# A change to a kernel

A Trainium2 kernel in raw Bass. Each change is traced through the code before it is run; then its result is given, and at the end why.

## The inputs

From the reference program:

~~~python
D_MODEL = 1024
BATCH = 1
SEQ = 512
DEPTH = 1
GRID_W = 64
CTX_LEN = 256
N_MIXERS = 4
EPS = 1e-6
N_MOD = 6
FNET_GROUPS = 4
FNET_GROUP_DIM = D_MODEL // FNET_GROUPS
NA_HEADS = 16
NA_HEAD_DIM = D_MODEL // NA_HEADS
NA_WIN_ROWS = 8
NA_WIN_COLS = 16
SG_CHUNK = 128
SG_GROUPS = 4
SG_DIM = D_MODEL
SG_GROUP_DIM = SG_DIM // SG_GROUPS
ATT_HEADS = 16
ATT_KV_HEADS = 4
ATT_GROUP = ATT_HEADS // ATT_KV_HEADS
ATT_HEAD_DIM = D_MODEL // ATT_HEADS
ATT_Q_BLOCK = 128
ROPE_THETA = 10000.0
FFN_DIM = 2816
FFN_CONV = 3
CONV_WIDTH = D_MODEL
CONV_K = 3
RET_HEADS = 4
RET_QK_DIM = D_MODEL // RET_HEADS
RET_V_DIM = 2 * RET_QK_DIM
RET_QK = RET_HEADS * RET_QK_DIM
RET_V = RET_HEADS * RET_V_DIM
CHUNK = 128
ROPE_BASE = 10000.0
D_FF = -(-8 * D_MODEL // (3 * 256)) * 256
IN_SIZES = (CONV_WIDTH, CONV_WIDTH, CONV_WIDTH, RET_QK, RET_QK, RET_V, RET_V, D_MODEL, D_MODEL)
N_IN = sum(IN_SIZES)
_drawn_inputs = setup_inputs
def setup_inputs(seed=0):
    out = dict(first_inputs(seed))
    for name, value in second_inputs(seed + 1).items():
        if name != "x":
            out[name + "_2"] = value
    return out
def setup_inputs(seed=0):
    import zlib
    import numpy as np
    out = dict(_drawn_inputs(seed))
    spreads = {}
    factors = {'b_mod': 3.503,
     'g_norm_mix': 8.0,
     'g_norm_ffn': 6.199,
     'b_ffn_conv': 21.598,
     'g_ret_2': 3.775}
    for name, (base, spread) in spreads.items():
        noise = np.random.default_rng([zlib.crc32(name.encode()), seed]).standard_normal(out[name].shape)
        drawn = base * np.exp(spread * noise) if base else spread * noise
        out[name] = jnp.asarray(drawn.astype(out[name].dtype))
    for name, factor in factors.items():
        out[name] = (out[name] * factor).astype(out[name].dtype)
    return out
~~~

## The kernel

This version passes the check below. Parts that the changes do not touch are left out, as marked.

~~~python
from contextlib import ExitStack
import numpy as np
import concourse.bass as bass
from concourse import mybir
P = 128
D = 1024
T = 512
KT = D // P
TT = T // P
FF = 2816
FT = FF // P
GROUP = 256
# ... lines 13 to 17 left out
MOD_STEPS = 2
# ... lines 19 to 22 left out
QUAD = 4
DOWN = FT // 2
REL = T + (TT - 1) * P
FNET = 0
UP = [FNET + KT, 0]
# ... lines 28 to 31 left out
HEAD1 = HEAD0 + 2 * QT + VT + KT + VT
HEADP = 2 * QT + VT + VT + VT
ROUT = HEAD1 + (HEADS - 1) * HEADP
WO = ROUT + VT
# ... lines 36 to 41 stand in the diff
           ("g_norm_ffn", KT), ("g_final", KT),
           ("w_ffn_conv", 3 * FT), ("b_ffn_conv", FT), ("g_mix_2", KT), ("w_conv_2", 3 * KT),
           ("g_ret_2", HEADS * VT), ("g_ffn_2", KT), ("g_final_2", KT)]
AT, _n = {}, 0
# ... lines 46 to 49 left out
EARLY = AT["g_norm_ffn"]
S_XR, S_DFT, S_DFTD, S_U = 0, 8, 12, 14
# ... lines 52 to 65 left out
def build(nc, t, out):
    F32, F32R = mybir.dt.float32, mybir.dt.float32r
    ALU, ACT = mybir.AluOpType, mybir.ActivationFunctionType
    MUL, ADD, SUB = ALU.mult, ALU.add, ALU.subtract
    ds = bass.ds
    ctx = ExitStack()
    with ctx:
        def sb(name, shape, dt=F32):
            return ctx.enter_context(nc.sbuf_tensor(name, shape, dt))
        def sem(name):
            return ctx.enter_context(nc.semaphore(name))
        res = sb("res", [P, KT, T])
        act_hi, act_lo = sb("act_hi", [P, KT, T], F32R), sb("act_lo", [P, KT, T], F32R)
        wide_hi, wide_lo = sb("wide_hi", [P, FT, T], F32R), sb("wide_lo", [P, FT, T], F32R)
# ... lines 80 to 82 left out
        tmp = sb("tmp", [P, 7, T])
# ... lines 84 to 87 left out
        mod = sb("mod", [P, 6 * KT])
        gain_ffn, gain_12 = sb("gain_ffn", [P, KT]), sb("gain_12", [P, KT])
        small = sb("small", [P, 8, TT])
        eps, eps_squared, zero = sb("eps", [P, 1]), sb("eps_squared", [P, 1]), sb("zero", [P, 1])
        ones = sb("ones", [P, P])
        eps_ones = sb("eps_ones", [P, P])
        ps = ctx.enter_context(nc.psum_tensor("ps", [P, 8, T], F32))
        early = tmp[:, 4, :]
        dec, silu_c, gain_mix, shift_dc, udc = (early[:, EARLY + 8 * i:EARLY + 8 * (i + 1)] for i in range(5))
# ... lines 97 to 112 left out
        def f32(ap):
            return ap.bitcast(F32)
# ... lines 115 to 121 left out
        def mod_loaded(c, k):
# ... lines 123 to 125 left out
            before = [b for b in range(c) if any(mod_place(b, j) == at for j in range(KT))]
# ... lines 127 to 130 left out
        x_loaded = [sem(f"x_loaded{i}") for i in range(TT)]
        early_loaded, dft_loaded, dftd_loaded, cols_loaded, dec_loaded = sem("early_loaded"), sem("dft_loaded"), sem("dftd_loaded"), sem("cols_loaded"), sem("dec_loaded")
        rope_loaded, xt_loaded, rel_loaded = sem("rope_loaded"), sem("xt_loaded"), sem("rel_loaded")
        modw_loaded = [sem(f"modw_loaded{i}") for i in range(MOD_LOADS)]
        modw_res_loaded = [sem(f"modw_res_loaded{i}") for i in range(MOD_LOADS // 2)]
        raw_loaded = [sem(f"raw_loaded{i}") for i in range(RAW)]
        dft_hi_made, dft_split = sem("dft_hi_made"), sem("dft_split")
        hi_made, split_done, panel_used = sem("hi_made"), sem("split_done"), sem("panel_used")
        consts_set = sem("consts_set")
        chain, act_chain = sem("chain"), sem("act_chain")
        silu_c_made, x_squared, x_std, x_rstd = sem("silu_c_made"), sem("x_squared"), sem("x_std"), sem("x_rstd")
        xr_hi_made, xr_made = sem("xr_hi_made"), sem("xr_made")
        lg_exp, lg_made = sem("lg_exp"), sem("lg_made")
# ... lines 144 to 150 stand in the diff
            [sem(f"{n}{i}") for i in range(4)]
            for n in ("res_squared", "squares_added", "norm_summed", "norm_std", "norm_rstd"))
        normed, norm_hi_made, act_ready = sem("normed"), *(
            [sem(f"{n}{i}") for i in range(3)] for n in ("norm_hi_made", "act_ready"))
        up_done, conv_step, silu_made, prod_made, prod_hi_made, wide_ready = (
            [sem(f"{n}{f}") for f in range(2)]
            for n in ("up_done", "conv_step", "silu_made", "prod_made", "prod_hi_made", "wide_ready"))
        dn_done, dn_free = [sem("dn_done0"), sem("dn_done1")], [sem("dn_free0"), sem("dn_free1")]
        mix_done, mix_step, mix_free, mix_hi_made, mix_ready = (
            sem(n) for n in ("mix_done", "mix_step", "mix_free", "mix_hi_made", "mix_ready"))
        gate_done, gate_scaled, gate_free = sem("gate_done"), sem("gate_scaled"), sem("gate_free")
        decay_args, decay_made = sem("decay_args"), sem("decay_made")
        qk_done, rot_step, rot_made, rot_hi_made, rot_ready = (
            sem(n) for n in ("qk_done", "rot_step", "rot_made", "rot_hi_made", "rot_ready"))
        v_done, v_summed, v_mean, v_hi_made, v_ready = (sem(n) for n in ("v_done", "v_summed", "v_mean", "v_hi_made", "v_ready"))
        s_done, s_decayed, s_hi_made, s_ready = (sem(n) for n in ("s_done", "s_decayed", "s_hi_made", "s_ready"))
        mid_done, mid_free, mid_added = sem("mid_done"), sem("mid_free"), sem("mid_added")
        o_done, o_squared, o_added, o_summed, o_std, o_rstd = (
            sem(n) for n in ("o_done", "o_squared", "o_added", "o_summed", "o_std", "o_rstd"))
        gsw_done, gsw_scaled, gsw_silu, o_gated, ret_made, ret_hi_made, ret_ready = (
            sem(n) for n in ("gsw_done", "gsw_scaled", "gsw_silu", "o_gated", "ret_made", "ret_hi_made", "ret_ready"))
        merge_hi_made, merge_ready = sem("merge_hi_made"), sem("merge_ready")
        wo_done, wo_free = sem("wo_done"), sem("wo_free")
        out_gained, out_made, out_made_pool = (
            [sem(f"{n}{i}") for i in range(2)] for n in ("out_gained", "out_made", "out_made_pool"))
        out_stored = sem("out_stored")
        block = ctx.enter_context(nc.Block())
        @block.sync
        def _(sp):
# ... lines 180 to 182 left out
            w_in = view(t["w_in_2"], KT)
            w_out_r = t["w_r_out_2"].rearrange("(h k p) n -> p h k n", h=HEADS, k=VT)
            def panel(p, slot, src, blocks, first=False):
                if not first:
# ... lines 187 to 194 stand in the diff
                        sp.wait_ge(xr_hi_made, TT)
                    before = [(b, j) for b in range(c) for j in range(KT) if at is not None and mod_place(b, j) == at]
                    if before:
                        b, j = before[-1]
                        sp.wait_ge(mod_step, b * KT + j + MOD_STEPS)
                    sp.dma_start(mod_weights(c, k, MOD_STEPS), view(t["w_mod"], KT)[:, k:k + MOD_STEPS, c * D:(c + 1) * D]
                                 ).then_inc(mod_loaded(c, k)[0], 16)
            w_fnet = view(t["w_fnet_out"], KT)
            def fnet_panel(m):
                panel(FNET + m, m % RAW, w_fnet[:, :, m * P:(m + 1) * P], KT, first=m < RAW)
# ... lines 205 to 209 left out
            mod_chunk(0)
            mod_chunk(1)
            sp.dma_start(raw[:, 2, :].rearrange("p (k n) -> p k n", k=2), view(t["dft_features"], 2)).then_inc(dftd_loaded, 16)
            sp.wait_ge(dft_split, 2)
            fnet_panel(0)
            fnet_panel(1)
            mod_chunk(2)
            sp.dma_start(cols[:, :], t["columns"][:, EARLY:]).then_inc(cols_loaded, 16)
            sp.dma_start(dec, t["decays"]).then_inc(dec_loaded, 16)
            sp.wait_ge(mod_step, KT + KT // 2)
            sp.dma_start(res[:, :, :], view(t["x_t"], KT)).then_inc(xt_loaded, 16)
# ... lines 221 to 231 stand in the diff
                base = UP[f] + PAIR * j
                slot = (UP[f] + PAIR * u) % RAW
                if f == 0:
                    g, v = w_up[:, :, ds(j * P, P)], w_up[:, :, ds(j * P + FF, P)]
# ... lines 236 to 301 left out
            for i in range(2):
                t_ = slice(i * HALF, (i + 1) * HALF)
                for m in (0, 1, 5, 2, 3, 6, 4, 7):
# ... lines 305 to 308 left out
                    sp.dma_start(out[m * P:(m + 1) * P, t_], gates[:, m, t_]).then_inc(out_stored, 16)
            sp.wait_ge(out_stored, 16 * 2 * KT)
        @block.gpsimd
        def _(pool):
            nc.gpsimd.memset(ones[:, :], 1.0).then_inc(consts_set, 1)
# ... lines 314 to 318 left out
            for n, (slots, s0) in enumerate((((0, 1), S_DFT), ((1, 2), S_DFT + 2), ((2, 3), S_DFTD))):
# ... lines 320 to 323 left out
                nc.gpsimd.tensor_scalar(dst_hi, src, 1.0, 0.0, MUL, ADD).then_inc(dft_hi_made, 1)
                pool.wait_ge(dft_hi_made, n + 1)
                nc.gpsimd.tensor_tensor(dst_lo, src, f32(dst_hi), SUB).then_inc(dft_split, 1)
            def split(p, slot, two, loads, first=False):
# ... lines 328 to 331 left out
                nc.gpsimd.tensor_scalar(w_hi[:, two, 1:], raw[:, slot, 1:], 1.0, 0.0, MUL, ADD).then_inc(hi_made, 1)
                pool.wait_ge(hi_made, p + 1)
                nc.gpsimd.tensor_tensor(w_lo[:, two, :], raw[:, slot, :], f32(w_hi[:, two, :]), SUB).then_inc(split_done, 1)
# ... lines 335 to 344 left out
            for i in range(2):
                t_ = slice(i * HALF, (i + 1) * HALF)
                for m in range(OUT_POOL, KT):
                    pool.wait_ge(out_gained[i], m + 1)
                    pool.wait_ge(norm_rstd[3], i + 1)
                    nc.gpsimd.tensor_tensor(gates[:, m, t_], gates[:, m, t_], tmp[:, 2, t_], MUL).then_inc(out_made_pool[i], 1)
        @block.tensor
        def _(pe):
            mm = nc.tensor.matmul
            def product(o, w, wl, a, al, start, stop, opens=False):
                ins = mm(o, w, a, start=start, stop=False)
                if opens:
                    ins.then_inc(panel_used, 1)
                mm(o, wl, a, start=False, stop=False)
# ... lines 359 to 365 stand in the diff
                    if ready:
# ... lines 367 to 372 stand in the diff
                    if tiles[0] == 0:
                        pe.wait_ge(xr_made, k + 1)
                    for m in tiles:
                        ins = product(ps[:, m % 7, :], xr_hi[:, k, m * P:(m + 1) * P], xr_lo[:, k, m * P:(m + 1) * P],
                                      wide_hi[:, S_DFT + k, :], wide_lo[:, S_DFT + k, :], k == 0, k == TT - 1)
                        if k == TT - 1:
                            ins.then_inc(u_done, 1)
            def mod_sums(c):
# ... lines 381 to 383 left out
                for u in range(KT):
                    ins = mm(ps[:, 7, c * KT + u:c * KT + u + 1], mod_acc(c)[:, u * P:(u + 1) * P], ones[:, 0:1],
# ... lines 386 to 390 left out
            dft_tokens([4])
            dft_tokens([5])
            dft_tokens([6])
            mod_sums(0)
# ... lines 395 to 400 stand in the diff
                if m < 3:
                    pe.wait_ge(u_made, 2 * m + 3)
                else:
                    pe.wait_ge(f_made, 3 * (m - 2))
                pe.wait_ge(u_made, m // 2 * 2 + 2)
                g, e = m // 2, m % 2
                for part, (c0, n) in enumerate(((0, half + 2), (half, half))):
                    for k in range(2):
                        sl = slice(part * GROUP + e * P, part * GROUP + (e + 1) * P)
                        ins = product(ps[:, 1 + 2 * (m % 3) + part, 0:n], wide_hi[:, S_DFTD + k, sl], wide_lo[:, S_DFTD + k, sl],
                                      wide_hi[:, S_U + 2 * g + k, c0:c0 + n], wide_lo[:, S_U + 2 * g + k, c0:c0 + n],
                                      k == 0, k == 1)
                ins.then_inc(f_done, 1)
            for m in range(KT - 1):
                if m == 1:
                    pe.wait_ge(f_made, 3 * KT)
                tile(ps[:, m, :], FNET + m, m % 2, act_hi, act_lo, (f_ready, 0) if m == 0 else None).then_inc(fnet_done, 1)
                if m in MOD_AFTER:
                    mod_sums(MOD_AFTER[m])
# ... lines 420 to 434 stand in the diff
                    mm(ps[:, banks[1], tokens], ones[:, :], tmp[:, 1, tokens], start=True, stop=False)
                    mm(ps[:, banks[1], tokens], eps_ones[:, :], tmp[:, 0, tokens], start=False, stop=True)
                mm(ps[:, banks[0], tokens], ones[:, :], tmp[:, 0, tokens], start=True, stop=True).then_inc(norm_summed[n], 1)
            def ffn_up(f):
                def pair(j, u):
                    if not isinstance(j, int):
                        pe.wait_ge(prod_made[f], j - 1)
                    for s in range(PAIR):
                        tile(ps[:, 2 * u + s, :], j * PAIR + UP[f] + s, s, act_hi, act_lo,
                             (act_ready[2], 0) if f == 1 and isinstance(j, int) and j + s == 0 else None).then_inc(up_done[f], 1)
# ... lines 445 to 459 left out
            def down_panel(f, q, k, two, p, order, start=False, stop=False, a0=None):
# ... lines 461 to 463 left out
                for n, (o, c) in enumerate(order):
                    a_hi, a_lo = (w[:, k * 2 + c, :] for w in (wide_hi, wide_lo))
                    ins = product(ps[:, 4 * q + o, :], *w_block(two, c * QUAD + o), a_hi, a_lo, start and c == 0, stop and c == 1,
                                  opens=n == 0)
                    if stop and c == 1:
                        ins.then_inc(dn_done[f], 1)
            def down_end(p0):
                pe.wait_ge(dn_free[1], QUAD)
                pe.wait_ge(split_done, p0 + 1)
                tiles = range(QUAD)
                order = ([(0, 0, o) for o in tiles] + [(1, 0, o) for o in tiles[:2]] + [(0, 1, o) for o in tiles] +
                         [(1, 0, o) for o in tiles[2:]] + [(1, 1, o) for o in tiles])
                for i, last, o in order:
                    t_ = halves[i]
                    if (i, last, o) == (0, 1, 0):
                        pe.wait_ge(split_done, p0 + 2)
                    for c in range(2):
                        k = 2 * (DOWN - 2 + last) + c
                        ins = product(ps[:, 4 * (1 - i) + o, t_], *w_block((p0 + last) % 2, c * QUAD + o),
                                      wide_hi[:, k, t_], wide_lo[:, k, t_], i == 1 and last == 0 and c == 0, last == 1 and c == 1,
# ... lines 484 to 490 stand in the diff
            def ffn_down(f):
                pe.wait_ge(prod_made[f], FT)
                by_c = [(o, c) for c in range(2) for o in range(QUAD)]
                by_o = [(o, c) for o in range(QUAD) for c in range(2)]
# ... lines 495 to 510 left out
            def conv_tiles(j, u, first=False):
                if not first:
                    pe.wait_ge(mix_free, j - 1)
                for s in range(3):
                    tile(ps[:, (3 + 3 * u + s) % 8, :], j * 3 + MIX + s, (u + s) % 2, act_hi, act_lo,
                         (act_ready[1], 0) if first and u + s == 0 else None).then_inc(mix_done, 1)
                    if first and u == 0 and s == 1:
                        norm(1, [1, 2])
            pe.wait_ge(dn_free[0], QUAD)
# ... lines 520 to 525 left out
            for g in range(4):
                tile(ps[:, 1 + g, :], GATE + g, g % 2, act_hi, act_lo).then_inc(gate_done, 1)
            with pe.Fori(1, 2 * KT // 4) as i:
                for u in range(4):
                    pe.wait_ge(gate_scaled, i * 4 + u - 3)
                    tile(ps[:, 1 + u, :], i * 4 + GATE + u, u % 2, act_hi, act_lo).then_inc(gate_done, 1)
# ... lines 532 to 536 left out
            def head_projections(h, base):
                for u in range(2 * QT):
                    if u == 2 * QT - 1 and not isinstance(h, int):
                        pe.wait_ge(ret_made, h * VT)
                    tile(ps[:, u, :], base + u, u % 2, act_hi, act_lo).then_inc(qk_done, 1)
# ... lines 542 to 572 left out
            def head_gate(h, base):
                pe.wait_ge(mid_free, h * KT + KT)
                for e in range(VT):
                    if e >= 2:
                        pe.wait_ge(gsw_scaled, h * VT + e - 1)
                    tile(ps[:, e % 2, :], base + e, e % 2, act_hi, act_lo).then_inc(gsw_done, 1)
                    if e == 0:
                        pe.wait_ge(o_added, h * (VT - 1) + VT - 1)
                        mm(ps[:, 2, :], ones[:, :], tmp[:, 5, :], start=True, stop=True).then_inc(o_summed, 1)
# ... lines 582 to 597 left out
            for m in range(KT):
# ... lines 599 to 602 left out
                tile(ps[:, m % 4, :], HEAD0 + 2 * QT + VT + m, m % 2, wide_hi[:, S_CONV:S_CONV + KT, :],
                     wide_lo[:, S_CONV:S_CONV + KT, :], (mix_ready, 0) if m == 0 else None).then_inc(mid_done, 1)
# ... lines 605 to 624 left out
        def _(act):
            do = nc.scalar.activation
            def hi_of(dst, src, made, **how):
                do(dst, src, ACT.Identity, **how).then_inc(made, 1)
            act.wait_ge(early_loaded, 16)
            do(silu_c, early_cols("c", 0, KT), ACT.Silu).then_inc(silu_c_made, 1)
            act.wait_ge(consts_set, 5)
            do(small[:, 6, 0:1], eps[:, :], ACT.Sqrt)
            def x_squares(a):
# ... lines 634 to 639 left out
                do(small[:, 1, a:a + 1], small[:, 0, a:a + 1], ACT.Sqrt, scale=1.0 / D, bias=eps[:, :]).then_inc(x_std, 1)
            def x_hi(a):
                act.wait_ge(x_rstd, a + 1)
                hi_of(xr_hi[:, a, :], x_tok[:, a, :], xr_hi_made, scale=small[:, 2, a:a + 1])
# ... lines 644 to 646 left out
            x_squares(2)
            x_hi(1)
            x_squares(3)
            x_hi(2)
# ... lines 651 to 659 stand in the diff
                hi_of(act_hi[:, m, :], tmp[:, 1 + 2 * (m % 2), :], f_hi_made)
            for m in range(KT):
                act.wait_ge(f_done, m + 1)
                if m >= 2:
                    act.wait_ge(f_made, 3 * (m - 1))
                do(tmp[:, 2 * (m % 2), 0:T // 2], ps[:, 2 + 2 * (m % 3), 0:T // 2], ACT.Identity).then_inc(f_q_copied, 1)
# ... lines 666 to 669 left out
            do(lgt[:, 0, :], dec, ACT.Abs).then_inc(act_chain, 1)
            act.wait_ge(act_chain, 1)
            do(lgt[:, 1, :], lgt[:, 0, :], ACT.Exp, scale=-1.0).then_inc(lg_exp, 1)
            def load_sqrt():
                do(small[:, 6, 0:1], eps[:, :], ACT.Sqrt)
            halves = [slice(i * HALF, (i + 1) * HALF) for i in range(2)]
            def square(n, m, tokens=slice(0, T), before=None):
                before = m - 1 if before is None else before
                if before > 0:
                    act.wait_ge(squares_added[n], before)
                do(tmp[:, 0 if m == 0 else 1, tokens], res[:, m, tokens], ACT.Square).then_inc(res_squared[n], 1)
            def square_both(m):
                if m >= 3:
                    act.wait_ge(squares_added[1], m - 2)
                s = 0 if m == 0 else 2 if m % 2 else 5
                do(tmp[:, s + 1, :], res[:, m, :], ACT.Square, scale=col("g_final", m))
                do(tmp[:, s, :], res[:, m, :], ACT.Square).then_inc(res_squared[1], 1)
            def gained_hi(n, m, gain):
                hi_of(act_hi[:, m, :], res[:, m, :], norm_hi_made[n], scale=gain)
            def std(n, dst, bank, tokens=slice(0, T), count=1):
                act.wait_ge(norm_summed[n], count)
                do(dst[:, tokens], ps[:, bank, tokens], ACT.Sqrt, scale=1.0 / D, bias=eps[:, :]).then_inc(norm_std[n], 1)
            def ffn_gate(f):
                def pair(j, u):
                    act.wait_ge(conv_step[f], j * 3 + 3 if f == 0 else j * 2 + 1)
                    do(tmp[:, 1, :], tmp[:, 0, :], ACT.Silu).then_inc(silu_made[f], 1)
                    act.wait_ge(prod_made[f], j + 1)
                    do(wide_hi[:, j, :], tmp[:, 2, :], ACT.Identity
# ... lines 698 to 701 left out
            load_sqrt()
            for m in range(KT - 1):
                act.wait_ge(fnet_free, m + 1)
                square(0, m)
# ... lines 706 to 716 stand in the diff
                act.wait_ge(dn_free[0], m + 1)
                gained_hi(1, m, gain_12[:, m:m + 1])
                if m < QUAD:
                    square_both(m)
            for m in range(QUAD, KT):
                square_both(m)
            act.wait_ge(norm_summed[1], 1)
            do(tmp[:, 4, :], ps[:, 2, :], ACT.Sqrt, scale=1.0 / D, bias=eps_squared[:, :]).then_inc(norm_std[1], 1)
            std(1, tmp[:, 6, :], 1)
# ... lines 726 to 736 left out
            def head(h):
                act.wait_ge(decay_args, h + 1)
                do(decay[:, :], decay[:, :], ACT.Exp).then_inc(decay_made, 1)
# ... lines 740 to 742 left out
                for a in range(TT):
                    act.wait_ge(v_done, h * TT + a + 1)
                    do(ps[:, 4 + a, :], ps[:, 4 + a, :], ACT.Identity, accum_out=small[:, 6, a:a + 1]).then_inc(v_summed, 1)
                act.wait_ge(v_summed, h * TT + TT)
                do(small[:, 7, :], small[:, 6, :], ACT.Identity, scale=-1.0 / V).then_inc(v_mean, 1)
# ... lines 748 to 753 left out
                for e in range(VT):
# ... lines 755 to 757 left out
                    do(tmp[:, 5 if e == 0 else 6, :], ps[:, 4 + e, :], ACT.Square).then_inc(o_squared, 1)
                def gate(e):
                    act.wait_ge(gsw_scaled, h * VT + e + 1)
                    do(tmp[:, e, :], tmp[:, e, :], ACT.Silu).then_inc(gsw_silu, 1)
# ... lines 762 to 766 left out
                do(tmp[:, 6, :], ps[:, 2, :], ACT.Sqrt, scale=1.0 / V, bias=eps[:, :]).then_inc(o_std, 1)
# ... lines 768 to 777 left out
            for m in range(KT):
                act.wait_ge(mid_added, (HEADS - 1) * KT + m + 1)
                hi_of(wide_hi[:, S_MERGE + m, :], gates[:, m, :], merge_hi_made)
            load_sqrt()
            for m in range(KT):
                act.wait_ge(wo_free, m + 1)
                gained_hi(2, m, col("g_ffn_2", m))
                square(2, m)
            std(2, tmp[:, 4, :], 4)
            ffn_gate(1)
# ... lines 788 to 807 stand in the diff
        @block.vector
        def _(dve):
            tt, ts, stt = nc.vector.tensor_tensor, nc.vector.tensor_scalar, nc.vector.scalar_tensor_tensor
            links = [0]
            def link(ins):
                links[0] += 1
                ins.then_inc(chain, 1)
                dve.wait_ge(chain, links[0])
            def lo_of(dst, src, hi, made, ready, n):
                dve.wait_ge(made, n)
                tt(dst, src, f32(hi), SUB).then_inc(ready, 1)
# ... lines 819 to 821 left out
            def x_lo(a):
                dve.wait_ge(x_rstd, a + 1)
                dve.wait_ge(xr_hi_made, a + 1)
                stt(out=xr_lo[:, a, :], in0=x_tok[:, a, :], scalar=small[:, 2, a:a + 1], in1=f32(xr_hi[:, a, :]),
                    op0=MUL, op1=SUB).then_inc(xr_made, 1)
# ... lines 827 to 834 left out
            def mod_chunk(c):
                if c == 2:
                    dve.wait_ge(mod_summed, 1)
                acc = mod_acc(c)
                for k in range(KT):
                    w = mod_weights(c, k)[:, 0, 0:D]
                    if k % MOD_STEPS == 0:
                        dve.wait_ge(*mod_loaded(c, k))
                    if k == 0:
                        ts(acc, w, silu_c[:, 0:1], None, MUL).then_inc(mod_step, 1)
                    else:
                        dve.wait_ge(mod_step, KT * c + k)
                        stt(out=acc, in0=w, scalar=silu_c[:, k:k + 1], in1=acc, op0=MUL, op1=ADD).then_inc(mod_step, 1)
            def mod_columns(c0, c1):
                s = slice(c0 * KT, c1 * KT)
                b = early_cols("b_mod", c0 * KT, (c1 - c0) * KT)
                dve.wait_ge(mod_summed, c1)
                tt(mod[:, s], ps[:, 7, s], b, ADD).then_inc(mod_read, 1)
                dve.wait_ge(mod_read, {2: 1, 3: 2, 5: 3, 6: 4}[c1])
            dve.wait_ge(silu_c_made, 1)
            mod_chunk(0)
            mod_chunk(1)
            mod_columns(0, 2)
            stt(out=gain_mix, in0=mod[:, KT:2 * KT], scalar=1.0, in1=early_cols("g_norm_mix", 0, KT),
                op0=ADD, op1=MUL).then_inc(u_scale_made, 1)
            ts(shift_dc, mod[:, 0:KT], float(T), None, MUL).then_inc(u_scale_made, 1)
            dve.wait_ge(u_scale_made, 2)
            dve.wait_ge(u_done, KT)
            dve.wait_ge(u0_copied, 1)
            nc.vector.tensor_copy(udc[:, 0:1], tmp[:, 0, 0:1])
            nc.vector.tensor_copy(udc[:, 1:7].rearrange("p (k o) -> p k o", o=1), ps[:, 1:7, 0:1])
            link(nc.vector.tensor_copy(udc[:, 7:8], ps[:, 0, 0:1]))
            link(tt(udc, udc, gain_mix, MUL))
# ... lines 868 to 876 stand in the diff
            for m in range(KT):
                even, odd, f = ps[:, 1 + 2 * (m % 3), :], tmp[:, 2 * (m % 2), :], tmp[:, 1 + 2 * (m % 2), :]
                if m >= 2:
                    dve.wait_ge(f_ready, m - 1)
                dve.wait_ge(f_q_copied, m + 1)
                tt(f[:, 1:half], even[:, 1:half], odd[:, 1:half], SUB).then_inc(f_made, 1)
                tt(f[:, T - 1:half:-1], even[:, 1:half], odd[:, 1:half], ADD).then_inc(f_made, 1)
                nc.vector.tensor_copy(f[:, 0:half + 1:half], even[:, 0:half + 1:half]).then_inc(f_made, 1)
            mod_chunk(2)
            dve.wait_ge(f_ready, KT)
            mod_chunk(3)
# ... lines 888 to 890 left out
            halves = [slice(i * HALF, (i + 1) * HALF) for i in range(2)]
            def add_squares(n, m, both=False, tokens=slice(0, T), squared=None, added=None):
                if m:
                    s = 1 if not both else 2 if m % 2 else 5
                    dve.wait_ge(res_squared[n], squared or m + 1)
                    if both:
                        tt(tmp[:, 1, :], tmp[:, 1, :], tmp[:, s + 1, :], ADD)
                    tt(tmp[:, 0, tokens], tmp[:, 0, tokens], tmp[:, s, tokens], ADD).then_inc(squares_added[n], 1)
                    dve.wait_ge(squares_added[n], added or m)
            def gained_lo(n, m, gain):
                dve.wait_ge(norm_hi_made[n], m + 1)
                stt(out=act_lo[:, m, :], in0=res[:, m, :], scalar=gain, in1=f32(act_hi[:, m, :]), op0=MUL, op1=SUB
                    ).then_inc(act_ready[n], 1)
            def rstd(n, std, count=1, tokens=slice(0, T)):
                dve.wait_ge(norm_std[n], count)
                nc.vector.reciprocal(std[:, tokens], std[:, tokens]).then_inc(norm_rstd[n], 1)
                dve.wait_ge(norm_rstd[n], count)
            dve.wait_ge(xt_loaded, 16)
            def fnet_residual(m, bank, tokens, n):
                dve.wait_ge(fnet_done, n)
                stt(out=res[:, m, tokens], in0=ps[:, bank, tokens], scalar=mod[:, 2 * KT + m:2 * KT + m + 1],
                    in1=res[:, m, tokens], op0=MUL, op1=ADD).then_inc(fnet_free, 1)
            for m in range(KT - 1):
                fnet_residual(m, m, slice(0, T), m + 1)
                if m:
                    add_squares(0, m - 1)
                if m == 2:
                    mod_chunk(4)
            add_squares(0, KT - 2)
# ... lines 920 to 927 stand in the diff
                    g, value = ps[:, 2 * u, :], ps[:, 2 * u + 1, :]
                    if f == 0:
                        w = [col("w_ffn_conv", j + FT * i) for i in range(3)]
                        c = tmp[:, 0, :]
                        ts(c, g, w[1], col("b_ffn_conv", j), MUL, ADD).then_inc(conv_step[f], 1)
                        dve.wait_ge(conv_step[f], j * 3 + 1)
                        stt(out=c[:, 1:T], in0=g[:, 0:T - 1], scalar=w[0], in1=c[:, 1:T], op0=MUL, op1=ADD).then_inc(conv_step[f], 1)
                        dve.wait_ge(conv_step[f], j * 3 + 2)
                        stt(out=c[:, 0:T - 1], in0=g[:, 1:T], scalar=w[2], in1=c[:, 0:T - 1], op0=MUL, op1=ADD).then_inc(conv_step[f], 1)
                        dve.wait_ge(up_done[f], j * 2 + 2)
                    else:
                        tt(tmp[:, 0, :], g, tmp[:, 4, :], MUL).then_inc(conv_step[f], 1)
                        dve.wait_ge(up_done[f], j * 2 + 2)
                        tt(tmp[:, 3, :], value, tmp[:, 4, :], MUL).then_inc(conv_step[f], 1)
# ... lines 942 to 944 left out
                    tt(tmp[:, 2, :], value, tmp[:, 1, :], MUL).then_inc(prod_made[f], 1)
                    hi, lo = (w[:, j, :] for w in (wide_hi, wide_lo))
                    lo_of(lo, tmp[:, 2, :], hi, prod_hi_made[f], wide_ready[f], j + 1)
                    dve.wait_ge(wide_ready[f], j + 1)
                with dve.Fori(0, FT // 2) as i:
# ... lines 950 to 966 stand in the diff
            mod_columns(5, 6)
            dve.wait_ge(lg_exp, 1)
            u, s, s2, p = (lgt[:, i, :] for i in (1, 2, 3, 4))
            link(ts(s, u, 2.0, None, ADD))
            link(nc.vector.reciprocal(s2, s))
            link(tt(s, u, s2, MUL))
            link(tt(s2, s, s, MUL))
            link(ts(p, s2, 1.0 / 17, None, MUL))
            for n in (15, 13, 11, 9, 7, 5, 3):
                link(stt(out=p, in0=p, scalar=1.0 / n, in1=s2, op0=ADD, op1=MUL))
            link(stt(out=p, in0=p, scalar=1.0, in1=s, op0=ADD, op1=MUL))
# ... lines 978 to 980 left out
            for m in range(KT):
                dve.wait_ge(dn_done[0], m + 1)
                stt(out=res[:, m, :], in0=ps[:, m, :], scalar=mod[:, 5 * KT + m:5 * KT + m + 1], in1=res[:, m, :],
                    op0=MUL, op1=ADD).then_inc(dn_free[0], 1)
# ... lines 985 to 995 left out
            with dve.Fori(0, KT // 2) as i:
                for u in range(2):
# ... lines 998 to 1002 left out
                    tt(x, xc, scale_squared, MUL).then_inc(mix_step, 1)
                    dve.wait_ge(mix_step, j * 6 + 1)
                    dve.wait_ge(mix_done, j * 3 + 3)
                    tt(g, gc, x, MUL).then_inc(mix_step, 1)
# ... lines 1007 to 1009 left out
                    stt(out=c[:, 1:T], in0=g[:, 0:T - 1], scalar=w[0], in1=c[:, 1:T], op0=MUL, op1=ADD).then_inc(mix_step, 1)
                    dve.wait_ge(mix_step, j * 6 + 4)
                    stt(out=c[:, 0:T - 1], in0=g[:, 1:T], scalar=w[2], in1=c[:, 0:T - 1], op0=MUL, op1=ADD).then_inc(mix_step, 1)
                    dve.wait_ge(mix_step, j * 6 + 5)
                    tt(x, gb, c, MUL).then_inc(mix_step, 1)
                    dve.wait_ge(mix_step, j * 6 + 6)
                    tt(tmp[:, 3, :], x, scale, MUL).then_inc(mix_free, 1)
# ... lines 1017 to 1024 left out
            def gate_scale(g, u):
# ... lines 1026 to 1028 left out
                tt(tmp[:, u, :], ps[:, 1 + u, :], scale, MUL).then_inc(gate_scaled, 1)
# ... lines 1030 to 1034 left out
            def head(h):
# ... lines 1036 to 1042 left out
                tt(decay[:, :], decay[:, :], tmp_wide, ADD).then_inc(decay_args, 1)
# ... lines 1044 to 1059 left out
                for a in range(TT):
                    dve.wait_ge(v_hi_made, h * TT + a + 1)
                    stt(out=wide_lo[:, S_V + a, :], in0=ps[:, 4 + a, :], scalar=small[:, 7, a:a + 1],
                        in1=f32(wide_hi[:, S_V + a, :]), op0=ADD, op1=SUB).then_inc(v_ready, 1)
# ... lines 1064 to 1075 left out
                if isinstance(h, int):
                    for m in range(KT):
                        dve.wait_ge(mid_done, m + 1)
                        tt(gates[:, m, :], ps[:, m % 4, :], gates[:, m, :], MUL).then_inc(mid_free, 1)
                else:
                    merge(h - 1)
                for e in range(1, VT):
                    dve.wait_ge(o_squared, h * VT + e + 1)
                    tt(tmp[:, 5, :], tmp[:, 5, :], tmp[:, 6, :], ADD).then_inc(o_added, 1)
                    dve.wait_ge(o_added, h * (VT - 1) + e)
                def gsw(e):
                    dve.wait_ge(gsw_done, h * VT + e + 1)
                    tt(tmp[:, e, :], ps[:, e % 2, :], scale, MUL).then_inc(gsw_scaled, 1)
# ... lines 1089 to 1092 left out
                def scaled(e):
                    dve.wait_ge(o_rstd, h + 1)
                    dve.wait_ge(o_gated, h * VT + e + 1)
                    tt(tmp[:, e, :], tmp[:, e, :], tmp[:, 6, :], MUL).then_inc(ret_made, 1)
# ... lines 1097 to 1116 left out
            def merge(h, last=False):
                dve.wait_ge(ret_ready, h * VT + VT)
                dve.wait_ge(s_ready, h * TT + (TT if last else 2 * TT))
                for m in range(KT):
# ... lines 1121 to 1123 left out
                    tt(tmp[:, m % 2, :], ps[:, m % 4, :], gates[:, KT + m, :], MUL).then_inc(mid_free, 1)
                    dve.wait_ge(mid_free, (h + 1) * KT + m + 1)
                    tt(gates[:, m, :], gates[:, m, :], tmp[:, m % 2, :], ADD).then_inc(mid_added, 1)
# ... lines 1127 to 1134 left out
            for s in range(2):
                ins = tt(rope[:, s, :], rope[:, s, :], scale, MUL)
            link(ins)
# ... lines 1138 to 1140 left out
            merge(HEADS - 1, last=True)
            dve.wait_ge(res_scaled, KT)
            for m in range(KT):
                dve.wait_ge(wo_done, m + 1)
                tt(res[:, m, :], ps[:, 4 + m % 4, :], res[:, m, :], ADD).then_inc(wo_free, 1)
                gained_lo(2, m, col("g_ffn_2", m))
# ... lines 1147 to 1171 stand in the diff
def kernel(**inputs):
    from concourse import bacc
    from concourse.bass_utils import run_bass_kernel_spmd
    F32 = mybir.dt.float32
# ... lines 1176 to 1181 left out
    arrays["x_t"] = np.ascontiguousarray(a["x"][0].T)
# ... lines 1183 to 1191 left out
~~~

## The check

Each version is built for the chip and then run in the instruction-level simulator with its race detector on. The run must end, and the outputs must be finite and agree with the reference within bounds. A version can fail by a data race, a semaphore race, a deadlock, NaN or inf, wrong values, a read of memory that it has not written, or a refusal by the build. The simulator fills memory that was never written with NaN and refuses most reads of bytes that still belong to an earlier tile.

## Change 1, to the kernel above

~~~diff
--- before.py
+++ after.py
@@ -36,6 +36,7 @@
 UP[1] = WO + KT
 DN[1] = UP[1] + PAIR * FT
 PANELS = DN[1] + 2 * DOWN
+NORMED = (3, 5, 6)
 HALF = T // 2
 XC, GB, GC, WQ, WK, WV, GSW, GA, GR = np.cumsum([0, D, D, D, D, D, 2 * D, 2 * D, D]).tolist()
 VECTORS = [("c", KT), ("b_mod", 6 * KT), ("g_norm_mix", KT),
@@ -144,7 +145,7 @@
         mod_step, mod_summed, mod_read, u_scale_made = (
             sem(n) for n in ("mod_step", "mod_summed", "mod_read", "u_scale_made"))
         res_scaled, keys_done, key_scale_made = sem("res_scaled"), sem("keys_done"), sem("key_scale_made")
-        u_done, u0_copied, u_hi_made, u_made = sem("u_done"), sem("u0_copied"), sem("u_hi_made"), sem("u_made")
+        u_done, u0_copied, udc_hi_made, udc_made, u_hi_made, u_made = sem("u_done"), sem("u0_copied"), sem("udc_hi_made"), sem("udc_made"), sem("u_hi_made"), sem("u_made")
         f_ready, f_done, f_q_copied, f_made, f_hi_made = sem("f_ready"), sem("f_done"), sem("f_q_copied"), sem("f_made"), sem("f_hi_made")
         fnet_done, fnet_free = sem("fnet_done"), sem("fnet_free")
         res_squared, squares_added, norm_summed, norm_std, norm_rstd = (
@@ -187,8 +188,8 @@
                     sp.wait_ge(split_done, p - RAW + 1)
                 dst = raw[:, slot, :].rearrange("p (k n) -> p k n", k=blocks)
                 sp.dma_start(dst, src).then_inc(raw_loaded[slot], 16)
-            def mod_chunk(c):
-                for k in range(0, KT, MOD_STEPS):
+            def mod_chunk(c, tiles=range(0, KT, MOD_STEPS)):
+                for k in tiles:
                     at = mod_place(c, k)
                     if at is None:
                         sp.wait_ge(xr_made, TT)
@@ -221,11 +222,12 @@
             sp.wait_ge(dft_split, 3)
             fnet_panel(2)
             fnet_panel(3)
-            mod_chunk(3)
+            mod_chunk(3, range(0, KT // 2, MOD_STEPS))
             fnet_panel(4)
+            mod_chunk(3, range(KT // 2, KT, MOD_STEPS))
             fnet_panel(5)
+            fnet_panel(6)
             mod_chunk(4)
-            fnet_panel(6)
             fnet_panel(7)
             sp.dma_start(rope[:, :, :], t["rope"].rearrange("s p n -> p s n")).then_inc(rope_loaded, 16)
             def up_panels(f, j, u):
@@ -359,7 +361,7 @@
                 return mm(o, w, al, start=False, stop=stop)
             def w_block(two, b, n=P):
                 return w_hi[:, two, b * n:(b + 1) * n], w_lo[:, two, b * n:(b + 1) * n]
-            def tile(o, p, two, a_hi, a_lo, ready=None, k=KT, part=0, parts=1, again=False):
+            def tile(o, p, two, a_hi, a_lo, ready=None, k=KT, part=0, parts=1, again=False, between=None):
                 if part == 0:
                     pe.wait_ge(split_done, p + 1)
                 for b in range(k):
@@ -367,6 +369,8 @@
                         pe.wait_ge(ready[0], ready[1] + b + 1)
                     ins = product(o, *w_block(two, parts * b + part), a_hi[:, b, :], a_lo[:, b, :], b == 0, b == k - 1,
                                   opens=not (isinstance(p, int) and p == 0) and part == 0 and b == 0 and not again)
+                    if between and b == k - 3:
+                        between()
                 return ins
             def dft_tokens(tiles):
                 for k in range(TT):
@@ -395,6 +399,7 @@
             pe.wait_ge(u0_copied, 1)
             dft_tokens([7])
             mod_sums(1)
+            pe.wait_ge(udc_made, 1)
             pe.wait_ge(dft_split, 3)
             half = T // 2
             for m in range(KT):
@@ -420,15 +425,16 @@
             pe.wait_ge(fnet_free, 2)
             halves = [slice(i * HALF, (i + 1) * HALF) for i in range(2)]
             m = KT - 1
+            def last_squares(i):
+                pe.wait_ge(res_squared[0], KT + i)
+                mm(ps[:, 4 + i, halves[i]], ones[:, :], tmp[:, 1, halves[i]], start=False, stop=True).then_inc(norm_summed[0], 1)
+            tile(ps[:, 0, halves[0]], FNET + m, m % 2, act_hi[:, :, halves[0]], act_lo[:, :, halves[0]]).then_inc(fnet_done, 1)
+            pe.wait_ge(squares_added[0], KT - 2)
             for i, t_ in enumerate(halves):
-                tile(ps[:, i, t_], FNET + m, m % 2, act_hi[:, :, t_], act_lo[:, :, t_], again=i > 0).then_inc(fnet_done, 1)
-                if i == 0:
-                    pe.wait_ge(squares_added[0], KT - 2)
-                    for b, s in enumerate(halves):
-                        mm(ps[:, 4 + b, s], ones[:, :], tmp[:, 0, s], start=True, stop=False)
-            for i, t_ in enumerate(halves):
-                pe.wait_ge(res_squared[0], KT + i)
-                mm(ps[:, 4 + i, t_], ones[:, :], tmp[:, 1, t_], start=False, stop=True).then_inc(norm_summed[0], 1)
+                mm(ps[:, 4 + i, t_], ones[:, :], tmp[:, 0, t_], start=True, stop=False)
+            tile(ps[:, 1, halves[1]], FNET + m, m % 2, act_hi[:, :, halves[1]], act_lo[:, :, halves[1]], again=True,
+                 between=lambda: last_squares(0)).then_inc(fnet_done, 1)
+            last_squares(1)
             def norm(n, banks, tokens=slice(0, T), added=KT - 1):
                 pe.wait_ge(squares_added[n], added)
                 if len(banks) == 2:
@@ -484,7 +490,7 @@
                                       opens=i == 0 and o == 0 and c == 0)
                     if last:
                         ins.then_inc(dn_done[1], 1)
-                    if (i, last, o) == (1, 1, 2):
+                    if (i, last, o) == (1, 1, 1):
                         pe.wait_ge(dn_free[1], KT)
                         norm(3, [4], halves[0], added=2 * QUAD - 1)
                 norm(3, [5], halves[1], added=2 * QUAD - 1 + QUAD)
@@ -651,9 +657,11 @@
             x_hi(3)
             act.wait_ge(u_done, 1)
             do(tmp[:, 0, :], ps[:, 0, :], ACT.Identity).then_inc(u0_copied, 1)
-            act.wait_ge(u_scale_made, 3)
-            do(wide_hi[:, S_U:S_U + KT, 0:1], udc.rearrange("p (k o) -> p k o", o=1), ACT.Identity)
-            for m in range(KT):
+            act.wait_ge(u_scale_made, 1)
+            for m in range(KT):
+                if m == 2:
+                    act.wait_ge(u_scale_made, 3)
+                    do(wide_hi[:, S_U:S_U + KT, 0:1], udc.rearrange("p (k o) -> p k o", o=1), ACT.Identity).then_inc(udc_hi_made, 1)
                 hi_of(wide_hi[:, S_U + m, 1:T], u_tile(m)[:, 1:T], u_hi_made, scale=gain_mix[:, m:m + 1])
             def f_hi(m):
                 act.wait_ge(f_made, 3 * (m + 1))
@@ -706,11 +714,14 @@
             for i, t_ in enumerate(halves):
                 act.wait_ge(fnet_free, KT + i)
                 square(0, KT - 1, t_)
+                if i == 0:
+                    std(0, tmp[:, 2, :], 4, t_, 1)
             for i, t_ in enumerate(halves):
-                std(0, tmp[:, 2, :], 4 + i, t_, i + 1)
+                if i:
+                    std(0, tmp[:, 2, :], 5, t_, 2)
                 for k in range(KT):
                     act.wait_ge(normed, i * KT + k + 1)
-                    hi_of(act_hi[:, k, t_], tmp[:, 5 + k % 2, t_], norm_hi_made[0], bias=mod[:, 3 * KT + k:3 * KT + k + 1])
+                    hi_of(act_hi[:, k, t_], tmp[:, NORMED[k % 3], t_], norm_hi_made[0], bias=mod[:, 3 * KT + k:3 * KT + k + 1])
             ffn_gate(0)
             load_sqrt()
             for m in range(KT):
@@ -788,20 +799,26 @@
             load_sqrt()
             def out_gain(m, i):
                 do(gates[:, m, halves[i]], res[:, m, halves[i]], ACT.Identity, scale=col("g_final_2", m)).then_inc(out_gained[i], 1)
+            def last_square(n, m, tokens):
+                if n >= 3:
+                    act.wait_ge(squares_added[3], n - 2)
+                do(tmp[:, 0 if n == 0 else 1 if n % 2 else 3, tokens], res[:, m, tokens], ACT.Square).then_inc(res_squared[3], 1)
             for m in range(KT):
                 act.wait_ge(dn_free[1], m + 1)
                 if m < QUAD:
-                    square(3, m)
+                    last_square(m, m, slice(0, T))
                     out_gain(m, 0)
                     out_gain(m, 1)
                 else:
-                    square(3, m, halves[0])
+                    last_square(m, m, halves[0])
             for m in range(QUAD, KT):
                 act.wait_ge(dn_free[1], m + QUAD + 1)
-                square(3, m, halves[1], before=m + QUAD - 1 if m > QUAD else QUAD - 1)
-                if m == QUAD + 2:
+                last_square(m + QUAD, m, halves[1])
+                if m == QUAD + 1:
                     std(3, tmp[:, 2, :], 4, halves[0], 1)
-                out_gain(m, 0)
+                if m < KT - 1:
+                    out_gain(m, 0)
+            out_gain(KT - 1, 0)
             std(3, tmp[:, 2, :], 5, halves[1], 2)
             for m in range(QUAD, KT):
                 out_gain(m, 1)
@@ -868,9 +885,9 @@
             tt(udc, udc, shift_dc, ADD).then_inc(u_scale_made, 1)
             for m in range(KT):
                 dve.wait_ge(u_hi_made, m + 1)
-                if m == 0:
-                    dve.wait_ge(u_scale_made, 3)
-                    tt(wide_lo[:, S_U:S_U + KT, 0:1], udc.rearrange("p (k o) -> p k o", o=1), f32(wide_hi[:, S_U:S_U + KT, 0:1]), SUB)
+                if m == 2:
+                    dve.wait_ge(udc_hi_made, 1)
+                    tt(wide_lo[:, S_U:S_U + KT, 0:1], udc.rearrange("p (k o) -> p k o", o=1), f32(wide_hi[:, S_U:S_U + KT, 0:1]), SUB).then_inc(udc_made, 1)
                 stt(out=wide_lo[:, S_U + m, 1:T], in0=u_tile(m)[:, 1:T], scalar=gain_mix[:, m:m + 1],
                     in1=f32(wide_hi[:, S_U + m, 1:T]), op0=MUL, op1=SUB).then_inc(u_made, 1)
             half = T // 2
@@ -920,8 +937,9 @@
             mod_columns(3, 5)
             link(stt(out=gain_ffn[:, :], in0=mod[:, 4 * KT:5 * KT], scalar=1.0,
                      in1=late_cols("g_norm_ffn", KT), op0=ADD, op1=MUL))
-            for i, t_ in enumerate(halves):
-                fnet_residual(KT - 1, i, t_, KT + i)
+            fnet_residual(KT - 1, 0, halves[0], KT)
+            rstd(0, tmp[:, 2, :], 1, halves[0])
+            fnet_residual(KT - 1, 1, halves[1], KT + 1)
             def ffn_product(f):
                 def pair(j, u):
                     dve.wait_ge(up_done[f], j * 2 + 1)
@@ -950,17 +968,18 @@
                     for u in range(2):
                         pair(i * 2 + u, u)
             for i, t_ in enumerate(halves):
-                rstd(0, tmp[:, 2, :], i + 1, t_)
+                if i:
+                    rstd(0, tmp[:, 2, :], 2, t_)
                 for k in range(KT + 1):
                     n = i * KT + k
                     if k < KT:
-                        if n >= 2:
-                            dve.wait_ge(act_ready[0], n - 1)
-                        stt(out=tmp[:, 5 + k % 2, t_], in0=res[:, k, t_], scalar=gain_ffn[:, k:k + 1], in1=tmp[:, 2, t_],
+                        if n >= 3:
+                            dve.wait_ge(act_ready[0], n - 2)
+                        stt(out=tmp[:, NORMED[k % 3], t_], in0=res[:, k, t_], scalar=gain_ffn[:, k:k + 1], in1=tmp[:, 2, t_],
                             op0=MUL, op1=MUL).then_inc(normed, 1)
                     if k:
                         dve.wait_ge(norm_hi_made[0], n)
-                        stt(out=act_lo[:, k - 1, t_], in0=tmp[:, 5 + (k - 1) % 2, t_], scalar=mod[:, 3 * KT + k - 1:3 * KT + k],
+                        stt(out=act_lo[:, k - 1, t_], in0=tmp[:, NORMED[(k - 1) % 3], t_], scalar=mod[:, 3 * KT + k - 1:3 * KT + k],
                             in1=f32(act_hi[:, k - 1, t_]), op0=ADD, op1=SUB).then_inc(act_ready[0], 1)
             ffn_product(0)
             mod_chunk(5)
@@ -1147,25 +1166,35 @@
                 add_squares(2, m)
             rstd(2, tmp[:, 4, :])
             ffn_product(1)
+            def last_added(n, tokens):
+                if n:
+                    dve.wait_ge(res_squared[3], n + 1)
+                    tt(tmp[:, 0, tokens], tmp[:, 0, tokens], tmp[:, 1 if n % 2 else 3, tokens], ADD).then_inc(squares_added[3], 1)
+                    dve.wait_ge(squares_added[3], n)
             for m in range(KT):
                 dve.wait_ge(dn_done[1], m + 1)
                 tt(res[:, m, :], ps[:, m, :], res[:, m, :], ADD).then_inc(dn_free[1], 1)
                 if m < QUAD:
-                    add_squares(3, m)
-                else:
-                    add_squares(3, m, tokens=halves[0])
+                    last_added(m, slice(0, T))
+                elif m > QUAD:
+                    last_added(m - 1, halves[0])
+            last_added(KT - 1, halves[0])
             def second_half(m):
-                o = m - QUAD
-                dve.wait_ge(dn_done[1], KT + o + 1)
-                tt(res[:, m, halves[1]], ps[:, o, halves[1]], res[:, m, halves[1]], ADD).then_inc(dn_free[1], 1)
-                add_squares(3, m, tokens=halves[1], squared=KT + o + 1, added=KT + o)
+                dve.wait_ge(dn_done[1], m + QUAD + 1)
+                tt(res[:, m, halves[1]], ps[:, m - QUAD, halves[1]], res[:, m, halves[1]], ADD).then_inc(dn_free[1], 1)
             def result(i):
                 for m in range(OUT_POOL):
                     dve.wait_ge(out_gained[i], m + 1)
                     tt(gates[:, m, halves[i]], gates[:, m, halves[i]], tmp[:, 2, halves[i]], MUL).then_inc(out_made[i], 1)
-            for m in range(QUAD, KT):
-                second_half(m)
+            second_half(QUAD)
+            second_half(QUAD + 1)
+            last_added(KT, halves[1])
+            last_added(KT + 1, halves[1])
             rstd(3, tmp[:, 2, :], 1, halves[0])
+            second_half(QUAD + 2)
+            second_half(QUAD + 3)
+            last_added(KT + 2, halves[1])
+            last_added(KT + 3, halves[1])
             result(0)
             rstd(3, tmp[:, 2, :], 2, halves[1])
             result(1)
~~~

### Trace

1. Hunks in diff order.
 - `NORMED = (3, 5, 6)`: tmp rows for normalised tiles.
 - New semaphores `udc_hi_made`, `udc_made`.
 - SP: `mod_chunk(c, tiles)`. Chunk 3 is halved around `fnet_panel(4)`, and panel 6 precedes chunk 4.
 - PE `tile`: `between` hook after block k-3.
 - PE: `wait_ge(udc_made, 1)` before the feature DFT.
 - PE tail of FNet: `last_squares(0)` moves inside the second half tile (banks 0, 1, 4, 5).
 - PE `down_end`: norm 3 moves from after (1,1,2) to after (1,1,1).
 - ACT: first u tiles wait for `u_scale_made` 1; the udc copy moves to m == 2.
 - ACT: `std(0)` of half 0 moves between the two squares; `NORMED` rows.
 - ACT end: `last_square`, rows 0/1/3.
 - DVE: udc low part at m == 2; first `rstd(0)` earlier; three normalised rows; `last_added`, reordered halves.

2. SP order. Could panel 6 ahead of chunk 4 deadlock? A panel waits `split_done, p - RAW + 1`. RAW is not printed; with RAW = 4 this is 3, the split of panel 2, which overwrites the w_hi half of panel 0 and needs fnet tile 1 to have started. Tile 1 needs `f_made` 24 and all f_ready, and a possible mod_sums(2) or (3). Both chunks are now issued before panel 6. DVE takes chunk 4 only at `if m == 2: mod_chunk(4)`, after tile 2, so nothing before tile 1 needs it. Panel 4 needs only an earlier split. Inside a chunk the waits look only at `b in range(c)`, so halving chunk 3 leaves order and counts unchanged. Closed.

3. u stage, semaphores. DVE increments `u_scale_made` with gain_mix (1), shift_dc (2), udc (3). ACT at `wait_ge(u_scale_made, 1)` needs gain_mix, which the first increment delivers; all come from one strict FIFO engine. Is u tile 1 in PSUM by then, when ACT has waited only for `u_done` 1? gain_mix follows `mod_columns(0, 2)`, which waits `mod_summed` 2; PE issues mod_sums(1) after `dft_tokens([7])`. The Trainium skill's TensorE page says MATMULs complete in program order, so all eight u tiles are complete. Closed.

4. u stage, column 0. At m == 2 ACT waits for 3, copies udc and increments `udc_hi_made`. DVE at m == 2 waits `u_hi_made` 3 and `udc_hi_made` 1. Its read of udc, written by its own earlier op, is ordered through ACT's wait for 3. It writes the low column and increments `udc_made`; PE waits for that before any feature product, so both parts of column 0 are ready. The wait cannot cycle: DVE and ACT need nothing from PE after mod_sums(1).

5. u stage, PSUM. dft_tokens puts tile m in bank m % 7, and tile 0 is copied to tmp[:, 0, :]. ACT now reads tile 1 (bank 1, columns 1..511) with only `u_scale_made` 1 behind it. DVE afterwards runs `tensor_copy(udc[:, 1:7]..., ps[:, 1:7, 0:1])`, which also reads bank 1. Nothing orders these two reads. They touch disjoint columns and neither writes, so it is no byte race. The Trainium skill's PSUM page says ScalarE-read with VectorE-read on one bank and quadrant collides if simultaneous. Timing: ACT first does m = 0 from SBUF, 511 elements, at least 186 + 0.83·511 ≈ 610 ns. DVE in that time has an 8-column multiply, a one-column copy and the six-column copy, all short. The copy should end before ACT reaches bank 1, but this is a timing margin, not an order. The definition of `u_tile` is left out; the banks above follow from the writes. Remains as the risk.

6. FNet tail on PE. Tile half 0 goes to bank 0, gated by `fnet_free` 2. `squares_added[0]` 6 implies residuals 0 to 6 are read, so banks 4 and 5 are free. Tile half 1 into bank 1 pauses after block 5 for `res_squared` 8. ACT's squares number 7 for m = 0..6, then 8 and 9 for the halves. Number 8 needs `fnet_free` 8, from DVE's half-0 residual on `fnet_done` 8, already issued. mod_columns(3, 5) precedes that residual and its sums were issued in the loop. No cycle. The open groups lie in banks 1, 4 and 5, so no first_mm clears another's bits.

7. ACT and DVE there. ACT: square half 0, std half 0 (`norm_summed` 1), then `fnet_free` 9. DVE: residual half 0, rstd on `norm_std` 1, residual half 1 on `fnet_done` 9. PE gives norm_summed 1, then finishes the tile. The chain goes forward. act_hi half 0 is overwritten only after ACT has seen `fnet_free` 9, when both tiles are done.

8. Three rows. n = 3 waits `act_ready` 1, the low part of n = 0; n = 7 waits 5, for n = 4; n = 8 waits 6, with eight done; k = 3 of half 1 (n = 11) waits 9, for n = 8. Before iteration n there are n - 1 low parts, so the wait is always met. Low part k - 1 waits `norm_hi_made` n, which needs only `normed` n. Is row 3 free? f tiles used it, and DVE waited `f_ready` 8. ffn_product(0) uses rows 0 to 2. The home of lgt and mod_acc is left out; accumulator 4 was consumed before this.

9. Final squares. Row reuse is by n - 2; n ≥ 3 waits `squares_added` n - 2, exactly that add. n = 2 first takes row 3, last read by DVE in ffn_product(1), before the dn_free ACT waits for. First trips: n = 3 needs add 1, which DVE does at m = 1. n = 6 needs add 4, done at m = 5; n = 7 needs add 5, at m = 6. Add 7 follows the loop.

10. PE at (1,1,1) waits `dn_free` 8 and `squares_added` 7. dn_done is 10 by then; DVE's loop needs 8, and add 7 needs only ACT's n = 7. Bank 4 was read by then. ACT: n = 8, n = 9, then std on `norm_summed` 1. DVE: second halves 4 and 5 (dn_done 9, 10), adds 8 and 9, rstd, then 6 and 7 with dn_done 11 and 12, which PE issues after the norm. n = 10 needs add 8, n = 11 add 9. Norm 5 waits 11, the last add. tmp[:, 0, halves[0]] is not written after add 7.

11. Results. `out_gained[0]` counts m = 0..3, then 4, 5, 6 in the loop and 7 after it: order kept, total 8. out_gained[1] is likewise 0..7. rstd counts 1 and 2 match pool's waits.

12. Every count and buffer traced closes. The riskiest new access is ACT's early read of bank 1 beside DVE's column-0 copy. Its data is ordered by `mod_summed` 2, and the two reads should be about one ACT instruction apart, though a strict bank-order checker would report it as a conflict. A pass is the forecast, with B as the alternative.

Verdict before the run: it passes the check (chance of passing: 71 in 100).

### Result

The version failed with a data race.

~~~text
PsumBankConflict: PSUM bank conflict (core 0): DVE READ(ps) and the earlier Activation READ(ps) both use PSUM bank 1, partitions 0-31, and nothing orders them: the earlier instruction is Activation instruction #17 and engine DVE is only synchronized with Activation instructions through #15.
Prior Instruction I-4808 : ACT Activation out=[dt.float32r@wide_hi_set+7681:[[11264, 128], [1, 511]]] in=[dt.float32@ps_set+513:[[4096, 128], [1, 511]], 0, dt.float32@tmp_set+2129:[[3584, 128], [1, 1]], 0] func=ActivationFunctionType.Identity  update:S[u_hi_made]++1
Current Instruction I-5455 : DVE TensorCopy out=[dt.float32@tmp_set+2145:[[3584, 128], [1, 6]]] in=[dt.float32@ps_set+512:[[4096, 128], [512, 6]]] 
~~~

## Trying a fix

Step 5 found this: Activation #17 is ACT's high part of tile 1, Current Instruction I-5455 the six-column udc copy, both reading bank 1. ACT's wait for u_scale_made 3 must precede tile 1, its first PSUM tile; tile 0 lies in tmp and may stay early.

~~~diff
--- before.py
+++ after.py
@@ -660,5 +660,5 @@
             act.wait_ge(u_scale_made, 1)
             for m in range(KT):
-                if m == 2:
+                if m == 1:
                     act.wait_ge(u_scale_made, 3)
                     do(wide_hi[:, S_U:S_U + KT, 0:1], udc.rearrange("p (k o) -> p k o", o=1), ACT.Identity).then_inc(udc_hi_made, 1)
~~~

The third u_scale_made increment follows DVE's linked copies, so every ACT read of banks 0 to 6 in the loop comes after them. DVE needs nothing from ACT between u0_copied and that increment, so no cycle appears. udc_hi_made merely comes one tile earlier, and DVE's wait at m == 2 still holds. The remaining risk is a fault in the FNet tail or the final squares that this message hid. Chance of passing: 84 in 100.

The patched version passed the check.

The run confirms that putting ACT's wait for `u_scale_made` 3 before tile 1 removes the reported conflict and that no other fault shows; the patched version was not run on a chip. This cures the fault. It gives up tile 1's early start, which now also waits for the multiply and add on `udc`; tile 0 keeps its overlap. That tile 0 lies in `tmp` is inferred, since `u_tile` is left out. The rest of the change stays.

## Why change 1 failed

Before the change, ACT's wait for `u_scale_made` 3 stood ahead of all u tiles, and that increment comes after DVE's three copies. The lowered wait is met by `gain_mix`, which DVE issues before them. The rule is in the message and in the Trainium skill's PSUM page: two engines' reads of one bank and quadrant collide even at disjoint columns. A chip is harmed if the reads overlap in time; whether they would here was not run.

The trace in hindsight. Step 5 found the pair and cited the collision rule, then set it aside on a duration estimate: "The copy should end before ACT reaches bank 1". The check fails an unordered bank conflict whatever the durations. Comparing where the third `u_scale_made` increment stood with the new wait for 1 would have shown the lost order.

Step 12 repeats the error. "Its data is ordered by `mod_summed` 2" is true, but it orders PE's writes before the readers, not the two readers. The step itself foresees that "a strict bank-order checker would report it as a conflict", and the check described is run with its race detector on, so that should have decided the forecast.

Step 5 is right to name bank 1 alone. After tile 1 the failing version waits for `u_scale_made` 3, so its later tiles are ordered behind the copies. The patched version moves that same wait one tile forward.

To carry over. When a wait count is lowered so that ScalarE may read PSUM earlier, list the VectorE reads and writes of the same banks that the old count had placed before it; an unordered pair on one bank and quadrant is a fault even when both only read, and an estimated time gap does not order it.
